# A change to a kernel

A Trainium2 kernel in Tile. Each change is traced through the code before it is run; then its result is given, and at the end why.

## The reference

~~~python
import jax, jax.numpy as jnp
from jax import lax
import numpy as np
D_MODEL = 1024
BATCH = 1
SEQ = 1024
DEPTH = 1
N_HEADS = 8
HEAD_DIM = 64
ATTN_WIDTH = N_HEADS * HEAD_DIM
IDX_HEADS = 8
IDX_DIM = 64
TOPK_MAX = 256
Q_BLOCK = 128
POOL_WINDOWS = (2, 4, 8, 16)
POOL_GROUPS = len(POOL_WINDOWS)
POOL_GROUP_DIM = 128
POOL_WIDTH = POOL_GROUPS * POOL_GROUP_DIM
D_FF = 2816
ROPE_THETA = 10000.0
EPS = 1e-6
SPLITS = (ATTN_WIDTH, HEAD_DIM, HEAD_DIM, IDX_HEADS * IDX_DIM, IDX_DIM, IDX_HEADS,
          POOL_WIDTH, D_MODEL, D_MODEL)
D_IN = sum(SPLITS)
SPLIT_POINTS = [int(c) for c in np.cumsum(SPLITS)[:-1]]
kernel_name = "hybrid_dsa_pool_macaron_block"
def rms_norm(x, g):
    xf = x.astype(jnp.float32)
    y = xf * lax.rsqrt(jnp.mean(xf * xf, axis=-1, keepdims=True) + EPS)
    return (y * g.astype(jnp.float32)).astype(x.dtype)
def rope_tables(positions, dim):
    inv_freq = ROPE_THETA ** (-jnp.arange(0, dim, 2, dtype=jnp.float32) / dim)
    ang = positions.astype(jnp.float32)[..., None] * inv_freq
    return jnp.cos(ang), jnp.sin(ang)
def apply_rope(x, cos, sin):
    xf = x.astype(jnp.float32)
    half = xf.shape[-1] // 2
    x1, x2 = xf[..., :half], xf[..., half:]
    return jnp.concatenate([x1 * cos - x2 * sin, x2 * cos + x1 * sin], axis=-1).astype(x.dtype)
def swiglu(h, w1, w3, w2):
    return (jax.nn.silu(h @ w1) * (h @ w3)) @ w2
def dsa_attention(q, k, v, qi, ki, wi, topk):
    B, S = q.shape[0], q.shape[1]
    n_blocks = S // Q_BLOCK
    scale = HEAD_DIM ** -0.5
    idx_scale = (IDX_DIM ** -0.5) * (IDX_HEADS ** -0.5)
    key_pos = jnp.arange(S)
    gather = jax.vmap(lambda t, i: t[i])
    def block(bi):
        start = bi * Q_BLOCK
        qb = lax.dynamic_slice_in_dim(q, start, Q_BLOCK, axis=1)
        qib = lax.dynamic_slice_in_dim(qi, start, Q_BLOCK, axis=1)
        wib = lax.dynamic_slice_in_dim(wi, start, Q_BLOCK, axis=1)
        qpos = start + jnp.arange(Q_BLOCK)
        causal = key_pos[None, :] <= qpos[:, None]
        dots = jnp.einsum('bqhd,bsd->bqhs', qib, ki).astype(jnp.float32)
        score = jnp.einsum('bqhs,bqh->bqs', jax.nn.relu(dots), wib.astype(jnp.float32)) * idx_scale
        score = jnp.where(causal[None], score, -jnp.inf)
        _, sel = lax.top_k(score, topk)
        valid = sel <= qpos[None, :, None]
        ks = gather(k, sel)
        vs = gather(v, sel)
        logits = jnp.einsum('bqhd,bqkd->bqhk', qb, ks).astype(jnp.float32) * scale
        logits = jnp.where(valid[:, :, None, :], logits, -jnp.inf)
        p = jax.nn.softmax(logits, axis=-1).astype(v.dtype)
        return jnp.einsum('bqhk,bqkd->bqhd', p, vs)
    out = lax.map(block, jnp.arange(n_blocks))
    return out.transpose(1, 0, 2, 3, 4).reshape(B, S, N_HEADS * HEAD_DIM)
def multiscale_pool(u, w, b, scale):
    B, S = u.shape[0], u.shape[1]
    ug = u.reshape(B, S, POOL_GROUPS, POOL_GROUP_DIM)
    count_base = jnp.arange(1, S + 1, dtype=jnp.float32)[None, :, None]
    outs = []
    for g, win in enumerate(POOL_WINDOWS):
        xg = ug[:, :, g].astype(jnp.float32)
        c = jnp.cumsum(xg, axis=1)
        lag = jnp.pad(c[:, :-win], ((0, 0), (win, 0), (0, 0)))
        mean = (c - lag) / jnp.minimum(count_base, float(win))
        outs.append(mean - xg)
    pooled = jnp.stack(outs, axis=2).astype(u.dtype)
    mixed = jnp.einsum('bsgc,gcd->bsgd', pooled, w) + b
    return mixed.reshape(B, S, POOL_WIDTH) * scale
def setup_inputs(seed: int = 0) -> dict:
    key = jax.random.key(seed)
    ks = jax.random.split(key, 24)
    L = DEPTH
    f32 = jnp.float32
    def nrm(k, shape, fan_in):
        return jax.random.normal(k, shape, f32) * (fan_in ** -0.5)
    def gain(k, shape):
        return 1.0 + 0.02 * jax.random.normal(k, shape, f32)
    return {
        "x": jax.random.normal(ks[0], (BATCH, SEQ, D_MODEL), f32),
        "positions": jnp.broadcast_to(jnp.arange(SEQ, dtype=jnp.int32), (BATCH, SEQ)),
        "ffn1_norm": gain(ks[1], (L, D_MODEL)),
        "ffn1_w1": nrm(ks[2], (L, D_MODEL, D_FF), D_MODEL),
        "ffn1_w3": nrm(ks[3], (L, D_MODEL, D_FF), D_MODEL),
        "ffn1_w2": nrm(ks[4], (L, D_FF, D_MODEL), D_FF),
        "mix_norm": gain(ks[5], (L, D_MODEL)),
        "w_in": nrm(ks[6], (L, D_MODEL, D_IN), D_MODEL),
        "q_norm": gain(ks[7], (L, HEAD_DIM)),
        "k_norm": gain(ks[8], (L, HEAD_DIM)),
        "pool_w": nrm(ks[9], (L, POOL_GROUPS, POOL_GROUP_DIM, POOL_GROUP_DIM), POOL_GROUP_DIM),
        "pool_b": 0.02 * jax.random.normal(ks[10], (L, POOL_GROUPS, POOL_GROUP_DIM), f32),
        "pool_scale": gain(ks[11], (L, POOL_WIDTH)),
        "proj_attn": nrm(ks[12], (L, ATTN_WIDTH, D_MODEL), ATTN_WIDTH),
        "proj_pool": nrm(ks[13], (L, POOL_WIDTH, D_MODEL), POOL_WIDTH),
        "w_out": nrm(ks[14], (L, D_MODEL, D_MODEL), D_MODEL),
        "ffn2_norm": gain(ks[15], (L, D_MODEL)),
        "ffn2_w1": nrm(ks[16], (L, D_MODEL, D_FF), D_MODEL),
        "ffn2_w3": nrm(ks[17], (L, D_MODEL, D_FF), D_MODEL),
        "ffn2_w2": nrm(ks[18], (L, D_FF, D_MODEL), D_FF),
    }
def reference(x, positions, ffn1_norm, ffn1_w1, ffn1_w3, ffn1_w2, mix_norm, w_in, q_norm, k_norm,
              pool_w, pool_b, pool_scale, proj_attn, proj_pool, w_out,
              ffn2_norm, ffn2_w1, ffn2_w3, ffn2_w2):
    B, S = x.shape[0], x.shape[1]
    topk = min(TOPK_MAX, S // 4)
    cos, sin = rope_tables(positions, HEAD_DIM)
    cos_h, sin_h = cos[:, :, None, :], sin[:, :, None, :]
    for l in range(DEPTH):
        x = x + 0.5 * swiglu(rms_norm(x, ffn1_norm[l]), ffn1_w1[l], ffn1_w3[l], ffn1_w2[l])
        h = rms_norm(x, mix_norm[l])
        z = h @ w_in[l]
        q, k, v, qi, ki, wi, u, g_attn, g_pool = jnp.split(z, SPLIT_POINTS, axis=-1)
        q = apply_rope(rms_norm(q.reshape(B, S, N_HEADS, HEAD_DIM), q_norm[l]), cos_h, sin_h)
        k = apply_rope(rms_norm(k, k_norm[l]), cos, sin)
        qi = apply_rope(qi.reshape(B, S, IDX_HEADS, IDX_DIM), cos_h, sin_h)
        ki = apply_rope(ki, cos, sin)
        y_attn = dsa_attention(q, k, v, qi, ki, wi, topk)
        y_pool = multiscale_pool(u, pool_w[l], pool_b[l], pool_scale[l])
        merged = (jax.nn.sigmoid(g_attn) * (y_attn @ proj_attn[l])
                  + jax.nn.sigmoid(g_pool) * (y_pool @ proj_pool[l]))
        x = x + merged @ w_out[l]
        x = x + 0.5 * swiglu(rms_norm(x, ffn2_norm[l]), ffn2_w1[l], ffn2_w3[l], ffn2_w2[l])
    return x
_drawn_inputs = setup_inputs
def setup_inputs(seed=0):
    import zlib
    import numpy as np
    out = dict(_drawn_inputs(seed))
    spreads = {}
    factors = {'ffn1_norm': 5.604,
     'mix_norm': 4.856,
     'q_norm': 8.0,
     'k_norm': 8.0,
     'pool_b': 5.43,
     'pool_scale': 6.535,
     'ffn2_norm': 7.906}
    for name, (base, spread) in spreads.items():
        noise = np.random.default_rng([zlib.crc32(name.encode()), seed]).standard_normal(out[name].shape)
        drawn = base * np.exp(spread * noise) if base else spread * noise
        out[name] = __import__('jax').numpy.asarray(drawn.astype(out[name].dtype))
    for name, factor in factors.items():
        out[name] = (out[name] * factor).astype(out[name].dtype)
    return out
~~~

## The kernel

This version passes the check below. Parts that the changes do not touch are left out, as marked.

~~~python
import concourse.bass as bass
import concourse.tile as tile
from concourse import mybir
from concourse.masks import make_identity
F32 = mybir.dt.float32
F32R = mybir.dt.float32r
I32 = mybir.dt.int32
F16 = mybir.dt.float16
AF = mybir.ActivationFunctionType
OP = mybir.AluOpType
AX = mybir.AxisListType
S = 1024
D = 1024
FF = 2816
NB = S // 128
ND = D // 128
NF = FF // 128
NPAIR = NF // 2
H = 8
HD = 64
TOPK = 256
C_Q, C_K, C_V, C_QI, C_KI, C_WI, C_U, C_GA, C_GP = 0, 512, 576, 640, 1152, 1216, 1224, 1736, 2760
WINDOWS = (2, 4, 8, 16)
EPS = 1e-6
IDX_SCALE = (64.0 ** -0.5) * (8.0 ** -0.5)
BIG = 1e30
ROUND = 12582912.0
INV_FREQ = [1.0, 0.7498942017555237, 0.5623413324356079, 0.4216965138912201, 0.3162277638912201,
            0.23713737726211548, 0.17782793939113617, 0.1333521455526352, 0.10000000149011612,
            0.0749894231557846, 0.05623413249850273, 0.04216964915394783, 0.03162277489900589,
            0.023713737726211548, 0.017782794311642647, 0.013335213996469975, 0.009999999776482582,
            0.007498942315578461, 0.005623413249850273, 0.0042169648222625256, 0.003162277629598975,
            0.0023713738191872835, 0.0017782794311642647, 0.0013335214462131262, 0.0010000000474974513,
            0.0007498941849917173, 0.000562341301701963, 0.0004216965171508491, 0.0003162277571391314,
            0.00023713737027719617, 0.00017782794020604342, 0.0001333521504420787]
TWO_PI_PIECES = []
_rest = 0x6487ED5110B4611A62633145C06E0E69
# ... lines 38 to 43 left out
def rr(ap):
    return ap.bitcast(F32R)
class Block:
    F_END = 71
    R_END = 136
    def __init__(self, tc, ins, out):
        self.tc, self.nc = tc, tc.nc
        self.i, self.out = ins, out
        self.pe_t = self.dv_t = 0.0
        self.bg = None
        self.nps = 0
        self.open = ()
    def cut(self, arena, end, kib, shape):
        n = 1
        for s in shape:
            n *= s
        o = int(round(kib * 256))
        assert o + n <= end * 256, (kib, shape)
        ap = arena[:, o:o + n]
        if len(shape) > 1:
            names = "abcd"[:len(shape)]
            ap = ap.rearrange(f"p ({' '.join(names)}) -> p {' '.join(names)}", **dict(zip(names, shape)))
        return ap
    def f(self, kib, *shape):
        return self.cut(self.fa, self.F_END, kib, shape)
    def r(self, kib, *shape):
        return self.cut(self.ra, self.R_END, kib, shape)
    def ps(self):
        while self.nps % 4 in self.open:
            self.nps += 1
        t = self.psum[:, self.nps % 4]
        self.nps += 1
        return t
    def mm(self, out, lhsT, rhs, start, stop):
        self.nc.tensor.matmul(out, rr(lhsT), rr(rhs), start=start, stop=stop)
        self.pe_t += max(108.0, rhs.free_size() * 0.4219)
    def tp(self, out, in_):
        self.nc.tensor.transpose(out, in_, self.ident)
        self.pe_t += 109.0
    def dve(self, n, fn, *a, **k):
        self.pump()
        self.dv_t = max(self.dv_t, self.pe_t) + 80.0 + 1.06 * n
        fn(*a, **k)
    def pump(self):
        while self.bg is not None and self.dv_t < self.pe_t:
            self.bg_step()
    def bg_step(self):
        c = next(self.bg, None)
        if c is None:
            self.bg = None
        else:
            self.dv_t += c
    def split(self, hi, lo, src, lo_on="dve"):
        nc = self.nc
        nc.scalar.copy(rr(hi), src)
        if lo_on == "dve":
            self.dve(src.free_size(), nc.vector.tensor_tensor, rr(lo), src, hi, op=OP.subtract)
        else:
            nc.gpsimd.tensor_tensor(rr(lo), src, hi, op=OP.subtract)
    def rsqrt(self, y, v, t):
        V = self.nc.vector
        V.tensor_scalar(t.bitcast(I32), v.bitcast(I32), 1, None, op0=OP.logical_shift_right)
        V.tensor_scalar(y.bitcast(I32), t.bitcast(I32), -1.0, float(0x5F3759DF), op0=OP.mult, op1=OP.add)
        for _ in range(3):
            V.tensor_tensor(t, y, y, op=OP.mult)
            V.tensor_tensor(t, t, v, op=OP.mult)
            V.tensor_scalar(t, t, -0.5, 1.5, op0=OP.mult, op1=OP.add)
            V.tensor_tensor(y, y, t, op=OP.mult)
        self.dv_t += 900
    def constants(self):
        nc = self.nc
        self.ident = self.f(0, 128)
        self.cos = self.f(0.5, 8, 64)
        self.sin = self.f(2.5, 8, 64)
        self.st = self.f(4.5, 128)
        self.cols = self.f(5.0, 128)
        self.inv = self.f(5.5, 32)
        self.cnt = self.f(5.625, 16)
        self.wi = self.f(5.6875, 64)
        self.state = self.f(70, 256)
        make_identity(nc, self.ident)
        for j, v in enumerate(INV_FREQ):
            nc.gpsimd.memset(self.inv[:, j:j + 1], v)
        for j in range(16):
            nc.gpsimd.memset(self.cnt[:, j:j + 1], float(j + 1))
        nc.vector.reciprocal(self.cnt, self.cnt)
    def small_inputs(self):
        nc = self.nc
# ... lines 132 to 136 left out
        nc.scalar.dma_start(rows[64:68, :], self.i["pool_scale"][0].rearrange("(g p) -> g p", p=128))
        nc.vector.tensor_copy(rows[0:8, :], pos.bitcast(I32)[0:8, :])
        t = self.ps()
        self.tp(t[:, 0, 0:128], rows)
        nc.vector.tensor_copy(self.cols, t[:, 0, 0:128])
        self.pool_b = self.cols[:, 32:36]
        self.pool_s = self.cols[:, 64:68]
    def rope_tables(self):
        nc = self.nc
        V = nc.vector
        ang, k, kh = (self.f(67 + j, 8, 32) for j in range(3))
        for b in range(NB):
            V.tensor_scalar(ang[:, b], self.inv, self.cols[:, b:b + 1], None, op0=OP.mult)
        V.tensor_scalar(k, ang, 0.15915494309189535, ROUND, op0=OP.mult, op1=OP.add)
        V.tensor_scalar(k, k, -ROUND, None, op0=OP.add)
        V.tensor_scalar(kh, k, 1.0 / 2048, ROUND, op0=OP.mult, op1=OP.add)
        V.tensor_scalar(kh, kh, -ROUND, 2048.0, op0=OP.add, op1=OP.mult)
        V.tensor_tensor(k, k, kh, op=OP.subtract)
        p = TWO_PI_PIECES
        for q, c in ((kh, p[0]), (kh, p[1]), (k, p[0]), (kh, p[2]), (k, p[1]), (kh, p[3]), (k, p[2]), (k, p[3])):
            V.scalar_tensor_tensor(ang, q, -c, ang, op0=OP.mult, op1=OP.add)
        V.tensor_scalar(ang, ang, 3.1415925, -3.1415925, op0=OP.min, op1=OP.max)
        V.scalar_tensor_tensor(k, ang, -1.0, ang, op0=OP.mult, op1=OP.max)
        V.tensor_scalar(k, k, -1.0, 1.5707963267948966, op0=OP.mult, op1=OP.add)
        A = nc.scalar
        A.activation(self.sin[:, :, 32:64], ang, AF.Sin)
        A.activation(self.cos[:, :, 0:32], k, AF.Sin)
        A.copy(self.cos[:, :, 32:64], self.cos[:, :, 0:32])
        A.mul(self.sin[:, :, 0:32], self.sin[:, :, 32:64], -1.0)
    def norm_square(self, b, hnat):
        self.nc.scalar.activation(hnat, self.X[:, b], AF.Square, accum_out=self.st[:, b:b + 1])
    def norm_stats(self, b, n):
        ss, y, t = (self.st[:, 8 * j + b:8 * j + b + n] for j in range(3))
        self.dve(0, self.nc.vector.tensor_scalar, ss, ss, 1.0 / D, EPS, op0=OP.mult, op1=OP.add)
        self.rsqrt(y, ss, t)
    def norm_scale(self, b, gain, hnat, both=True):
        nc = self.nc
        x, y = self.X[:, b], self.st[:, 8 + b:9 + b]
        if both and b % 2:
            nc.scalar.activation(hnat, x, AF.Copy, scale=y)
            nc.gpsimd.tensor_tensor(hnat, hnat, gain, op=OP.mult)
        else:
            self.dve(1024, nc.vector.scalar_tensor_tensor, hnat, x, y, gain, op0=OP.mult, op1=OP.mult)
    def norm_front(self, b, gain, hnat):
        self.norm_square(b, hnat)
        self.norm_stats(b, 1)
        self.norm_scale(b, gain, hnat)
    def norm_back(self, b, hnat):
        nc = self.nc
        t = self.ps()
        tt = t.rearrange("p a (c n) -> p (a c) n", n=128)
        for c in range(ND):
            self.tp(tt[:, c], hnat[:, c * 128:(c + 1) * 128])
        hi, lo = (self.H[:, j, :, b * 128:(b + 1) * 128] for j in range(2))
        nc.scalar.copy(rr(hi), tt)
        self.dve(1024, nc.vector.tensor_tensor, rr(lo), tt, hi, op=OP.subtract)
    def gain_row(self, dst, src):
        self.nc.scalar.dma_start(dst, src.to_broadcast([128, D]))
    def wide(self, z, whi, wlo, src, n, cols=((0, 512), (512, 1024))):
        zf = z.rearrange("p a n -> p (a n)")
        for c in range(n):
            for j, (w, s) in enumerate(((whi, 0), (whi, 1), (wlo, 0))):
                for a, b in cols:
                    self.mm(zf[:, a:b], w[:, c], src(s, c)[:, a:b], start=(c == 0 and j == 0),
                            stop=(c == n - 1 and j == 2))
    def h(self, s, c):
        return self.H[:, s, c]
    def down(self, b, acts, ws, scale):
        y = self.ps()
        last = len(acts) - 1
        for k, (a, w) in enumerate(zip(acts, ws)):
            for j, (s, t) in enumerate(((0, 0), (0, 1), (1, 0))):
                for n in range(2):
                    self.mm(y[:, n], a[:, s, b * 128:(b + 1) * 128], w[:, t, n * 512:(n + 1) * 512],
                            start=(k == 0 and j == 0), stop=(k == last and j == 2))
        x = self.X[:, b]
        self.dve(1024, self.nc.vector.scalar_tensor_tensor, x, y.rearrange("p a n -> p (a n)"), scale, x, op0=OP.mult,
                 op1=OP.add)
    def ffn(self, w1, w3, w2, begin, start, hooks, last):
        nc = self.nc
# ... lines 217 to 220 left out
        at = [self.r(o, 2, 1024) for o in (112, 120, 128)]
# ... lines 222 to 225 left out
        def load13(p, j):
            if p < NPAIR:
                nc.sync.dma_start(raw[j], w13[j][:, :, p * 256:(p + 1) * 256])
        def load2(p):
            if p < NPAIR:
                nc.sync.dma_start(w2raw, w2v[:, 2 * p:2 * p + 2, :])
        def split13(u):
            if u < nu:
                p, q = divmod(u, 4)
                f, j = divmod(q, 2)
                s = spl[u % 4]
                self.split(s[:, 0], s[:, 1], raw[j][:, :, f * 128:(f + 1) * 128])
                if f == 1:
                    load13(p + 1, j)
        def split2(p):
            for f in range(2):
                self.split(w2s[f][:, 0], w2s[f][:, 1], w2raw[:, f])
            load2(p + 1)
        def finish(f, z1, z3):
            a = at[f % 3]
            nc.scalar.activation(tmp, z1.rearrange("p a n -> p (a n)"), AF.Silu)
            self.dve(1024, nc.vector.tensor_tensor, tmp, z3.rearrange("p a n -> p (a n)"), tmp, op=OP.mult)
            self.split(a[:, 0], a[:, 1], tmp)
        def pair_down(p, b):
            self.down(b, [at[(2 * p + f) % 3] for f in range(2)], w2s, 0.5)
# ... lines 251 to 257 left out
                    def quarter(z, k, q):
                        self.wide(z, spl[k][:, 0], spl[k][:, 1], self.h, ND, ((q * 256, q * 256 + 256),))
# ... lines 260 to 290 left out
    def rope(self, E, out, x, n, b, t1, t2):
        c = self.cos[:, b].unsqueeze(1).to_broadcast([128, n, 64])
        s0 = self.sin[:, b, 0:32].unsqueeze(1).to_broadcast([128, n, 32])
        s1 = self.sin[:, b, 32:64].unsqueeze(1).to_broadcast([128, n, 32])
        E.tensor_tensor(t1, x, c, op=OP.mult)
        E.tensor_tensor(t2[:, :, 0:32], x[:, :, 32:64], s0, op=OP.mult)
        E.tensor_tensor(t2[:, :, 32:64], x[:, :, 0:32], s1, op=OP.mult)
        E.tensor_tensor(out, t1, t2, op=OP.add)
    def narrow(self, b, parts, n, which=(0, 1)):
        t = self.ps()
        for c in range(ND):
            h = [self.H[:, s, c, b * 128:(b + 1) * 128] for s in range(2)]
            for j, (s, w) in enumerate(((0, 0), (0, 1), (1, 0))):
                for k in which:
                    self.mm(t[:, k, 0:n], h[s], parts[k][w](c), start=(c == 0 and j == 0), stop=(c == ND - 1 and j == 2))
        return t
    def ab_places(self):
        self.abraw = [self.fa[:, 38 * 256 + k * 2336:38 * 256 + (k + 1) * 2336].rearrange("p (c e) -> p c e", e=292)
                      for k in range(2)]
        o = 64 * 256
        t = [self.ra[:, o + k * 2336:o + (k + 1) * 2336].rearrange("p (c e) -> p c e", e=292) for k in range(3)]
        b0 = self.ra[:, o + 3 * 2336:o + 3 * 2336 + 1168].rearrange("p (c e) -> p c e", e=292)
        b1 = self.r(120, 4, 292)
        self.ab_tiles = (t, b0, b1)
        whole = lambda x: lambda c: x[:, c]
        self.ab = [[whole(t[0]), whole(t[1])], [whole(t[2]), lambda c: b0[:, c] if c < 4 else b1[:, c - 4]]]
    def ab_split(self, step):
        t, b0, b1 = self.ab_tiles
        nc, raw = self.nc, self.abraw
        if step == 0:
            nc.scalar.copy(rr(t[0]), raw[0])
        elif step == 1:
            nc.gpsimd.tensor_tensor(rr(t[1]), raw[0], t[0], op=OP.subtract)
        else:
            nc.scalar.copy(rr(t[2]), raw[1])
            nc.gpsimd.tensor_tensor(rr(b0), raw[1][:, 0:4], t[2][:, 0:4], op=OP.subtract)
            nc.gpsimd.tensor_tensor(rr(b1), raw[1][:, 4:8], t[2][:, 4:8], op=OP.subtract)
    def mix(self, nback):
        nc = self.nc
        A, V, P = nc.scalar, nc.vector, nc.gpsimd
# ... lines 331 to 343 left out
        Wk = f(22.5, 1024)
# ... lines 345 to 351 left out
        def load_pair(j):
            if j < 10:
                nc.sync.dma_start(raws[j % 2], winv[:, :, cols20[2 * j]:cols20[2 * j] + 256])
        def split_unit(u):
            if u < 20:
                k = u % 2
                s = ring[u % 3]
                self.split(s[:, 0], s[:, 1], raws[(u // 2) % 2][:, :, k * 128:(k + 1) * 128], "pool")
                if k == 1:
                    load_pair(u // 2 + 2)
        def unit(u):
            z = self.ps()
            s = ring[u % 3]
            self.wide(z, s[:, 0], s[:, 1], self.h, ND)
            return flat(z)
        def idx_cols(b):
            return self.narrow(b, self.ab, 292, which=(0, 1) if b >= 2 else (1,))
        def idx_take(b, t):
            z = zab[b % 2]
            if b >= 2:
                A.copy(z.rearrange("p (a n) -> p a n", a=2), t[:, :, 0:292])
                A.activation(self.wi[:, b * 8:b * 8 + 8], z[:, 576:584], AF.Copy, scale=IDX_SCALE)
            else:
                A.copy(z[:, 292:584], t[:, 1, 0:292])
        def idx_front(b):
            z = zab[b % 2]
            h0 = 0 if b >= 2 else 8
            n = 9 - h0
            z3 = z[:, h0 * 64:576].rearrange("p (h d) -> p h d", d=64)
            self.rope(P if b >= 2 else V, rt1[:, 0:n], z3, n, b, rt1[:, 0:n], rt2[:, 0:n])
            if b >= 2:
                A.copy(rr(qn[:, 0:8, 0]), rt1[:, 0:8])
                self.dve(512, V.tensor_tensor, qn[:, 0:8, 1], rt1[:, 0:8], qn[:, 0:8, 0], op=OP.subtract)
            kk = rt1[:, n - 1:n].to_broadcast([128, 2, 64])
            A.copy(rr(qn[:, 8]), kk)
            self.dve(128, V.tensor_tensor, qn[:, 9], kk, qn[:, 8], op=OP.subtract)
        def idx_turn(b):
            if b >= 2:
                t = self.ps().rearrange("p a (c n) -> p (a c) n", n=128)
                for h in range(8):
                    self.tp(t[:, h], flat(qn[:, h]))
                A.copy(rr(qiS[b % 2]), t)
            t = self.ps()
            for j in range(2):
                self.tp(t[:, 0, j * 128:(j + 1) * 128], flat(qn[:, 8 + j]))
            A.copy(rr(kiS[:, :, b * 128:(b + 1) * 128]), t[:, 0, 0:256].rearrange("p (a n) -> p a n", a=2))
        def idx_scores(b):
            L = (b + 1) * 128
# ... lines 400 to 417 left out
        st = self.state
        def cells(j, g):
            return st[:, 6 * j + 3 * g:6 * j + 3 * g + 3]
# ... lines 421 to 426 left out
            def count(g, thr, op):
                for k, b in enumerate(groups[g]):
                    V.tensor_scalar(junk[0][:, 0:n_of(b)], Ss[b], one(thr, k) if thr is not None else 0.0, None, op0=op,
                                    op1=OP.add, accum_out=one(cnt(g), k))
                    yield cost(b)
# ... lines 432 to 441 left out
            def take(g, bit):
                if g == 0:
                    V.tensor_tensor(acc(g).bitcast(I32), cnt(g), c0, op=OP.is_ge)
                else:
                    V.tensor_scalar(acc(g).bitcast(I32), cnt(g), TOPK - 0.5, None, op0=OP.is_ge)
                V.tensor_scalar(acc(g).bitcast(I32), acc(g).bitcast(I32), bit, None, op0=OP.logical_shift_left)
                V.tensor_tensor(key(g).bitcast(I32), key(g).bitcast(I32), acc(g).bitcast(I32), op=OP.bitwise_or)
            def candidate(g, bit):
                V.tensor_scalar(cand(g).bitcast(I32), key(g).bitcast(I32), 1 << bit, None, op0=OP.bitwise_or)
                V.tensor_tensor(cand(g).bitcast(I32), cand(g).bitcast(I32), (up(0) if g == 0 else flip(1)).bitcast(I32),
                                op=OP.bitwise_xor)
# ... lines 453 to 497 left out
        ppraw = [f(30.5, 4, 256)] + [f(58, 4, 256)] * 3
        pps = [r(132, 2, 4, 128), r(128, 2, 4, 128)]
# ... lines 500 to 518 left out
        def pool_out(g):
            z = self.ps()
            self.wide(z, pws[:, 0, g:g + 1], pws[:, 1, g:g + 1], lambda s, c: pooled[g % 2][:, s], 1)
            y = u32[g % 2]
            self.dve(1024, V.tensor_scalar, y, flat(z), self.pool_b[:, g:g + 1], self.pool_s[:, g:g + 1], op0=OP.add,
                     op1=OP.mult)
            self.split(ypool[g][:, 0], ypool[g][:, 1], y)
        def load_pp(j):
            if j < 4:
                nc.sync.dma_start(ppraw[j], ppv[:, :, j * 256:(j + 1) * 256])
        def gate_out(e, z, buf):
            A.activation(buf, z, AF.Sigmoid)
            nc.scalar.dma_start(self.d_gate[e], buf)
            self.pump()
        for b in range(NB):
            t = idx_cols(b)
            idx_take(b, t)
            nback(b)
            if b == 2:
                load_pair(0)
                nc.sync.dma_start(pwraw, i["pool_w"][0].rearrange("g c d -> c g d"))
            if b >= 4:
                idx_scores(b - 2)
# ... lines 542 to 551 left out
        split_unit(1)
        idx_scores(NB - 2)
        idx_turn(NB - 1)
        A.copy(u32[0], unit(0))
        split_unit(2)
        idx_scores(NB - 1)
        self.split(pws[:, 0], pws[:, 1], pwraw, "pool")
        window(0)
        self.bg = topk()
        def next_unit(u):
            z = unit(u)
            split_unit(u + 2)
            return z
        A.copy(u32[1], next_unit(1))
        window(1)
        load_pp(0)
        gate_out(0, next_unit(2), early)
        gate_out(1, next_unit(3), early)
        pool_out(0)
        A.copy(u32[0], next_unit(4))
        window(2)
        pool_out(1)
        A.copy(u32[1], next_unit(5))
        window(3)
        gate_out(2, next_unit(6), early)
        pool_out(2)
        gate_out(3, next_unit(7), early)
        pool_out(3)
        rawCD = [f(26.5, 8, 320), f(38, 8, 320)]
        cd = [[r(80, 8, 320), r(90, 8, 320)], [r(100, 8, 320), r(120, 8, 320)]]
        held = None
        for e in range(8):
            A.activation(sg, next_unit(8 + e), AF.Sigmoid)
            if held is not None:
                nc.scalar.dma_start(self.d_pool[held], stage[held % 2])
            pp = pps[e % 2]
            k = e % 2
            self.split(pp[:, 0], pp[:, 1], ppraw[e // 2][:, :, k * 128:k * 128 + 128], "pool")
            if e == 0 or k == 1 and e > 1:
                load_pp(e // 2 + 1)
            z2 = self.ps()
            self.wide(z2, pp[:, 0], pp[:, 1], lambda s, c: ypool[c][:, s], 4)
            self.dve(1024, V.tensor_tensor, stage[e % 2], flat(z2), sg, op=OP.mult)
            held = e
            if e == 4:
                nc.sync.dma_start(rawCD[0], winv[:, :, 0:320])
        for e in range(4, 8):
            z = next_unit(12 + e)
            if e == 4:
                nc.scalar.dma_start(self.d_pool[held], stage[held % 2])
                self.split(cd[0][0], cd[0][1], rawCD[0], "pool")
            gate_out(e, z, stage[e % 2])
            if e == 5:
                nc.sync.dma_start(rawCD[1], winv[:, :, 320:640])
            if e == 6:
                self.split(cd[1][0], cd[1][1], rawCD[1], "pool")
        cdp = [[(lambda x: lambda c: x[:, c])(x) for x in p] for p in cd]
        qnat = f(38, 8, 8, 64)
        kS = r(64, 2, 1024)
        vS = r(72, 8, 2, 64)
        zcd = [f(54, 640), f(56.5, 640)]
        sets = [tuple(f(59.25 + 2.25 * j, 9, 64) for j in range(3)), tuple(f(26.5 + 2.25 * j, 9, 64) for j in range(3))]
        khl = [f(68, 2, 2, 64), f(69, 2, 2, 64)]
        gq = f(67.25, 64)
        gk = f(67.5, 64)
        nc.sync.dma_start(gq, i["q_norm"].to_broadcast([128, 64]))
        nc.sync.dma_start(gk, i["k_norm"].to_broadcast([128, 64]))
        def qkv_front(b, t):
            z = zcd[b % 2]
            y, t1, t2 = sets[b % 2]
            A.copy(z.rearrange("p (a n) -> p a n", a=2), t[:, :, 0:320])
            z3 = z[:, 0:576].rearrange("p (h d) -> p h d", d=64)
            A.activation(t1, z3, AF.Square)
            ss, yv, tv = (self.st[:, 72 + 9 * j:81 + 9 * j] for j in range(3))
            self.dve(576, V.tensor_reduce, ss, t1, op=OP.add, axis=AX.X)
            V.tensor_scalar(ss, ss, 1.0 / HD, EPS, op0=OP.mult, op1=OP.add)
            self.rsqrt(yv, ss, tv)
            self.dve(576, V.tensor_tensor, y, z3, yv.unsqueeze(2).to_broadcast([128, 9, 64]), op=OP.mult)
            self.dve(512, V.tensor_tensor, y[:, 0:8], y[:, 0:8], gq.unsqueeze(1).to_broadcast([128, 8, 64]), op=OP.mult)
            self.dve(64, V.tensor_tensor, y[:, 8], y[:, 8], gk, op=OP.mult)
            self.rope(V, t1, y, 9, b, t1, t2)
            self.dv_t += 2000
            A.mul(qnat[:, b], t1[:, 0:8], -0.125)
            kk = t1[:, 8:9].to_broadcast([128, 2, 64])
            kb = khl[b % 2]
            A.copy(rr(kb[:, 0]), kk)
            P.tensor_tensor(kb[:, 1], kk, kb[:, 0], op=OP.subtract)
            self.split(vS[:, b, 0], vS[:, b, 1], z[:, 576:640], "pool")
        def qkv_turn(b):
            t = self.ps()
            for j in range(2):
                self.tp(t[:, 0, j * 128:(j + 1) * 128], flat(khl[b % 2][:, j]))
            A.copy(rr(kS[:, :, b * 128:(b + 1) * 128]), t[:, 0, 0:256].rearrange("p (a n) -> p a n", a=2))
        for b in range(NB):
            t = self.narrow(b, cdp, 320)
            if b > 1:
                qkv_turn(b - 2)
            qkv_front(b, t)
            self.pump()
        yT = r(0, 2, 4, 1024)
        pT = [r(32, 2, 8, 2, 128), r(48, 2, 8, 2, 128)]
        lbuf = [f(o, 1024) for o in (58, 62, 54, 66)]
        qS = [r(76, 8, 128), r(80, 8, 128)]
        qhl = f(33, 8, 2, 64)
        ybuf = f(30.5, 4, 128)
        ybot = f(32.5, 128)
        pav = i["proj_attn"][0].rearrange("(c p) e -> p c e", p=128)
        paraw = [f(26.5, 4, 256), f(62, 4, 256), f(66, 4, 256), f(62, 4, 256)]
        pas = [r(o, 2, 4, 128) for o in (84, 88, 92)]
        nc.sync.dma_start(paraw[0], pav[:, :, 0:256])
        def split_pa(e):
            if e < 8:
                p = pas[e % 3]
                k = e % 2
                self.split(p[:, 0], p[:, 1], paraw[e // 2][:, :, k * 128:k * 128 + 128], "pool")
        def q_split(b):
            self.split(qhl[:, :, 0], qhl[:, :, 1], qnat[:, b], "pool")
        def q_turn(b):
            t = self.ps().rearrange("p a (c n) -> p (a c) n", n=128)
            for h in range(8):
                self.tp(t[:, h], flat(qhl[:, h]))
            A.copy(rr(qS[b % 2]), t)
        def logits(s):
            b, h = divmod(s, 8)
            L = (b + 1) * 128
            if b >= 2 and h == 0:
                while b not in done:
                    self.bg_step()
            t = self.ps()
            for j in range(2):
                for n in range(0, L, 512):
                    w = min(512, L - n)
                    self.mm(t[:, n // 512, 0:w], qS[b % 2][:, h], kS[:, j, n:n + w], start=(j == 0), stop=(j == 1))
            p = lbuf[s % 4][:, 0:L]
            o = 100 + 4 * (s % 4)
            mx, sm = self.st[:, o:o + 1], self.st[:, o + 1:o + 2]
            bias = Ss[b] if b >= 2 else tri[:, 128 * (1 - b):256]
            self.dve(L, V.tensor_tensor_reduce, out=p, in0=flat(t)[:, 0:L], in1=bias, op0=OP.add, op1=OP.min, scale=1.0,
                     scalar=3e38, accum_out=mx)
            A.activation(p, p, AF.Exp, bias=mx, scale=-1.0, accum_out=sm)
            V.reciprocal(sm, sm)
            P.tensor_scalar(p, p, sm, 1.0, op0=OP.mult, op1=OP.mult)
        def turn(s):
            b, h = divmod(s, 8)
            p = lbuf[s % 4]
            dst = pT[(s // 2) % 2]
            t = self.ps().rearrange("p a (c n) -> p (a c) n", n=128)
            for c in range(b + 1):
                self.tp(t[:, c], p[:, c * 128:(c + 1) * 128])
            hi, lo = (dst[:, j, 0:b + 1, h % 2] for j in range(2))
            A.copy(rr(hi), t[:, 0:b + 1])
            self.dve((b + 1) * 128, V.tensor_tensor, rr(lo), t[:, 0:b + 1], hi, op=OP.subtract)
        def mixv(s):
            b, h = divmod(s, 8)
            src = pT[(s // 2) % 2]
            o = self.ps()[:, 0, 0:256]
            for c in range(b + 1):
                for j in range(2):
                    self.mm(o, flat(vS[:, c]), flat(src[:, j, c]), start=(c == 0 and j == 0), stop=(c == b and j == 1))
            hp = h // 2
            for k in range(2):
                rows = slice(64 * k, 64 * k + 64)
                A.copy(ybot[rows], o[64:128, 128 * k:128 * k + 128])
                self.dve(128, V.tensor_tensor, ybuf[rows, hp], o[0:64, 128 * k:128 * k + 128], ybot[rows], op=OP.add)
            if hp == 3:
                self.split(yT[:, 0, :, b * 128:(b + 1) * 128], yT[:, 1, :, b * 128:(b + 1) * 128], ybuf, "pool")
        steps = NB * H
        q_split(0)
        q_turn(0)
        qkv_turn(NB - 2)
        for s in range(steps + 4):
            if s < steps:
                if s // 8 + 1 < NB:
                    if s % 8 == 0:
                        q_split(s // 8 + 1)
                    if s % 8 == 4:
                        q_turn(s // 8 + 1)
                logits(s)
            if s == 2:
                qkv_turn(NB - 1)
            if 2 <= s < steps + 2:
                turn(s - 2)
            if s >= 4 and s % 2 == 0:
                mixv(s - 3)
            if s in (40, 44):
                split_pa((s - 40) // 4)
        self.bg = None
        wos = [r(o, 2, 1024) for o in (96, 104)]
        mg = [r(o, 2, 1024) for o in (112, 120, 128)]
        gate = [f(38, 1024), f(42, 1024)]
        pool = [f(46, 1024), f(50, 1024)]
        woraw = f(54, 2, 1024)
        wov = i["w_out"][0].rearrange("(e p) d -> p e d", p=128)
        def load_stage(e):
            if e < 8:
                nc.sync.dma_start(gate[e % 2], self.d_gate[e])
                nc.sync.dma_start(pool[e % 2], self.d_pool[e])
        def load_pa(j):
            nc.sync.dma_start(paraw[j], pav[:, :, j * 256:(j + 1) * 256])
        load_stage(0)
        load_stage(1)
        load_pa(1)
        nc.sync.dma_start(woraw, wov[:, 0:2])
        load_pa(2)
        for b in range(NB):
            nc.sync.dma_start(self.X[:, b], self.d_x[b])
        for e in range(8):
            z = self.ps()
            self.wide(z, pas[e % 3][:, 0], pas[e % 3][:, 1], lambda s, c: yT[:, s, c], 4)
            split_pa(e + 2)
            if e == 3:
                load_pa(3)
            ga = gate[e % 2]
            self.dve(1024, V.tensor_tensor, ga, flat(z), ga, op=OP.mult)
            P.tensor_tensor(ga, ga, pool[e % 2], op=OP.add)
            self.split(mg[e % 3][:, 0], mg[e % 3][:, 1], ga)
            load_stage(e + 2)
            if e % 2 == 0:
                if e > 0:
                    for b in range(NB):
                        self.down(b, [mg[(e - 2) % 3], mg[(e - 1) % 3]], wos, 1.0)
                for k in range(2):
                    self.split(wos[k][:, 0], wos[k][:, 1], woraw[:, k])
                if e < 6:
                    nc.sync.dma_start(woraw, wov[:, e + 2:e + 4])
        return lambda b: self.down(b, [mg[6 % 3], mg[7 % 3]], wos, 1.0)
    def run(self):
        tc, nc, i = self.tc, self.nc, self.i
        with tc.tile_pool(name="arena", bufs=1) as pool, \
                tc.tile_pool(name="acc", bufs=1, space=bass.MemoryType.PSUM) as pp, \
                tc.tile_pool(name="spill", bufs=1, space=bass.MemoryType.DRAM) as dr:
            self.fa = pool.tile([128, self.F_END * 256], F32, name="fa")
            self.ra = pool.tile([128, self.R_END * 256], F32, name="ra")
            self.psum = pp.tile([128, 4, 2, 512], F32, name="psum")
            self.d_x = dr.tile([8, 128, 1024], F32, name="d_x")
            self.d_pool = dr.tile([8, 128, 1024], F32, name="d_pool")
            self.d_gate = dr.tile([8, 128, 1024], F32, name="d_gate")
# ... lines 789 to 792 left out
            winv = i["w_in"][0].rearrange("(c p) e -> p c e", p=128)
            gain = self.f(66, 1024)
            hn = [self.f(o, 1024) for o in (54, 58, 62)]
            hm = [self.f(o, 1024) for o in (38, 42, 62)]
            self.ab_places()
            def pair(b, h):
                self.norm_square(b, h[b % 3])
                self.norm_square(b + 1, h[b % 3])
                self.norm_stats(b, 2)
                self.norm_scale(b, gain, h[b % 3])
            def odd(b, h):
                self.norm_scale(b, gain, h[b % 3])
            def back(b, h):
                self.norm_back(b, h[b % 3])
            def after_sum(b, h):
                if b == 1:
                    pair(0, h)
                    odd(1, h)
                if b == 3:
                    pair(2, h)
                if b == 4:
                    back(0, h)
                    back(1, h)
                    odd(3, h)
                if b == 5:
                    pair(4, h)
                if b == 6:
                    back(2, h)
                    back(3, h)
                    odd(5, h)
                if b == 7:
                    pair(6, h)
            def after_all(k, h):
                back(2 * k, h)
                back(2 * k + 1, h)
                if k == 2:
                    odd(7, h)
            def begin1(load13, split13):
                for b in range(2):
                    nc.sync.dma_start(self.X[:, b], xv[b])
                self.gain_row(gain, i["ffn1_norm"])
                load13(0, 0)
                for b in range(2, 4):
                    nc.sync.dma_start(self.X[:, b], xv[b])
                load13(0, 1)
                for b in range(4, 8):
                    nc.sync.dma_start(self.X[:, b], xv[b])
                self.constants()
                pair(0, hn)
                odd(1, hn)
                split13(0)
                pair(2, hn)
            def start1(q):
                back(2 * q, hn)
                back(2 * q + 1, hn)
                if q < 3:
                    odd(2 * q + 3, hn)
                if q < 2:
                    pair(2 * q + 4, hn)
            def hooks1(u, *a):
                if u == 2:
                    self.small_inputs()
                if u == 4:
                    self.rope_tables()
                if u == 4 * NPAIR - 4:
                    nc.sync.dma_start(self.abraw[0], winv[:, :, 640:932])
                if u == 4 * NPAIR - 3:
                    self.ab_split(0)
                if u == "down" and a[0] == NPAIR - 1:
                    nc.sync.dma_start(self.abraw[1], winv[:, :, 932:1224])
                    self.gain_row(gain, i["mix_norm"])
                if u == 4 * NPAIR - 2:
                    self.ab_split(1)
                if u == 4 * NPAIR - 1:
                    self.ab_split(2)
            def last1(b):
                after_sum(b, hm)
                if b % 2:
                    for k in (b - 1, b):
                        nc.scalar.dma_start(self.d_x[k], self.X[:, k])
            self.ffn(i["ffn1_w1"][0], i["ffn1_w3"][0], i["ffn1_w2"][0], begin1, start1, hooks1, last1)
            def nback(b):
                if b in (0, 2):
                    after_all(2 + b // 2, hm)
            last_down = self.mix(nback)
            def begin2(load13, split13):
                load13(0, 0)
                load13(0, 1)
                self.gain_row(gain, i["ffn2_norm"])
                for b in range(NB):
                    last_down(b)
                    if b == 0:
                        split13(0)
                    after_sum(b, hn)
            def start2(q):
                if q in (1, 3):
                    after_all(2 + q // 2, hn)
            def last2(b):
                nc.sync.dma_start(ov[b], self.X[:, b])
            self.ffn(i["ffn2_w1"][0], i["ffn2_w3"][0], i["ffn2_w2"][0], begin2, start2, lambda *a: None, last2)
_INS = ["x", "positions", "ffn1_norm", "ffn1_w1", "ffn1_w3", "ffn1_w2", "mix_norm", "w_in", "q_norm", "k_norm",
        "pool_w", "pool_b", "pool_scale", "proj_attn", "proj_pool", "w_out", "ffn2_norm", "ffn2_w1", "ffn2_w3",
        "ffn2_w2"]
def kernel(**inputs):
# ... lines 897 to 901 left out
    for name in _INS:
        a = _np.ascontiguousarray(inputs[name])
        arrays[f"in_{name}_dram"] = a
        args[name] = nc.dram_tensor(f"in_{name}_dram", a.shape, mybir.dt.from_np(a.dtype), kind="ExternalInput").ap()
    out = nc.dram_tensor("out_0_dram", (1, S, D), F32, kind="ExternalOutput").ap()
# ... lines 907 to 911 left out
~~~

## The check

Each version is built for the chip and then run in the instruction-level simulator with its race detector on. The run must end, and the outputs must be finite and agree with the reference within bounds. A version can fail by a data race, a semaphore race, a deadlock, NaN or inf, wrong values, a read of memory that it has not written, or a refusal by the build. The simulator fills memory that was never written with NaN and refuses most reads of bytes that still belong to an earlier tile. Tile gives a tile its slot at its first write; tiles of one tag take their slots in the order in which the code first writes them, while other ready work may be reordered; a deadlock over slots is found when the kernel is built.

## Change 1, to the kernel above

~~~diff
--- before.py
+++ after.py
@@ -25,6 +25,7 @@
 IDX_SCALE = (64.0 ** -0.5) * (8.0 ** -0.5)
 BIG = 1e30
 ROUND = 12582912.0
+NEWTON = -8192.0
 INV_FREQ = [1.0, 0.7498942017555237, 0.5623413324356079, 0.4216965138912201, 0.3162277638912201,
             0.23713737726211548, 0.17782793939113617, 0.1333521455526352, 0.10000000149011612,
             0.0749894231557846, 0.05623413249850273, 0.04216964915394783, 0.03162277489900589,
@@ -100,16 +101,18 @@
             self.dve(src.free_size(), nc.vector.tensor_tensor, rr(lo), src, hi, op=OP.subtract)
         else:
             nc.gpsimd.tensor_tensor(rr(lo), src, hi, op=OP.subtract)
-    def rsqrt(self, y, v, t):
+    def rsqrt_guess(self, y, v, t):
         V = self.nc.vector
         V.tensor_scalar(t.bitcast(I32), v.bitcast(I32), 1, None, op0=OP.logical_shift_right)
         V.tensor_scalar(y.bitcast(I32), t.bitcast(I32), -1.0, float(0x5F3759DF), op0=OP.mult, op1=OP.add)
-        for _ in range(3):
+    def rsqrt(self, y, v, t):
+        V = self.nc.vector
+        self.rsqrt_guess(y, v, t)
+        for c in (3.0, 12.0, 768.0):
             V.tensor_tensor(t, y, y, op=OP.mult)
             V.tensor_tensor(t, t, v, op=OP.mult)
-            V.tensor_scalar(t, t, -0.5, 1.5, op0=OP.mult, op1=OP.add)
-            V.tensor_tensor(y, y, t, op=OP.mult)
-        self.dv_t += 900
+            V.scalar_tensor_tensor(y, t, c, y, op0=OP.subtract, op1=OP.mult)
+        self.dv_t += 2200
     def constants(self):
         nc = self.nc
         self.ident = self.f(0, 128)
@@ -166,9 +169,17 @@
     def norm_square(self, b, hnat):
         self.nc.scalar.activation(hnat, self.X[:, b], AF.Square, accum_out=self.st[:, b:b + 1])
     def norm_stats(self, b, n):
+        V = self.nc.vector
+        col = lambda j: [self.st[:, 8 * j + k:8 * j + k + 1] for k in range(b, b + n)]
         ss, y, t = (self.st[:, 8 * j + b:8 * j + b + n] for j in range(3))
-        self.dve(0, self.nc.vector.tensor_scalar, ss, ss, 1.0 / D, EPS, op0=OP.mult, op1=OP.add)
-        self.rsqrt(y, ss, t)
+        self.dve(0, V.tensor_scalar, ss, ss, 1.0 / D, EPS, op0=OP.mult, op1=OP.add)
+        self.rsqrt_guess(y, ss, t)
+        for c in (3.0, 12.0, 768.0):
+            for yy, vv, tt in zip(col(1), col(0), col(2)):
+                V.scalar_tensor_tensor(tt, yy, yy, vv, op0=OP.mult, op1=OP.mult)
+            for yy, tt in zip(col(1), col(2)):
+                V.scalar_tensor_tensor(yy, tt, c, yy, op0=OP.subtract, op1=OP.mult)
+        self.dv_t += 1800
     def norm_scale(self, b, gain, hnat, both=True):
         nc = self.nc
         x, y = self.X[:, b], self.st[:, 8 + b:9 + b]
@@ -190,8 +201,9 @@
         hi, lo = (self.H[:, j, :, b * 128:(b + 1) * 128] for j in range(2))
         nc.scalar.copy(rr(hi), tt)
         self.dve(1024, nc.vector.tensor_tensor, rr(lo), tt, hi, op=OP.subtract)
-    def gain_row(self, dst, src):
-        self.nc.scalar.dma_start(dst, src.to_broadcast([128, D]))
+    def gain_row(self, dst, src, queue):
+        queue.dma_start(dst, src.to_broadcast([128, D]))
+        self.nc.vector.tensor_scalar(dst, dst, 1.0 / NEWTON, None, op0=OP.mult)
     def wide(self, z, whi, wlo, src, n, cols=((0, 512), (512, 1024))):
         zf = z.rearrange("p a n -> p (a n)")
         for c in range(n):
@@ -580,22 +592,27 @@
         rawCD = [f(26.5, 8, 320), f(38, 8, 320)]
         cd = [[r(80, 8, 320), r(90, 8, 320)], [r(100, 8, 320), r(120, 8, 320)]]
         held = None
+        def split_pp(e):
+            if e < 8:
+                pp = pps[e % 2]
+                k = e % 2
+                self.split(pp[:, 0], pp[:, 1], ppraw[e // 2][:, :, k * 128:k * 128 + 128], "pool")
+                if e == 0 or k == 1 and e > 1:
+                    load_pp(e // 2 + 1)
+        split_pp(0)
         for e in range(8):
+            split_pp(e + 1)
             A.activation(sg, next_unit(8 + e), AF.Sigmoid)
             if held is not None:
                 nc.scalar.dma_start(self.d_pool[held], stage[held % 2])
             pp = pps[e % 2]
-            k = e % 2
-            self.split(pp[:, 0], pp[:, 1], ppraw[e // 2][:, :, k * 128:k * 128 + 128], "pool")
-            if e == 0 or k == 1 and e > 1:
-                load_pp(e // 2 + 1)
             z2 = self.ps()
             self.wide(z2, pp[:, 0], pp[:, 1], lambda s, c: ypool[c][:, s], 4)
             self.dve(1024, V.tensor_tensor, stage[e % 2], flat(z2), sg, op=OP.mult)
             held = e
             if e == 4:
                 nc.sync.dma_start(rawCD[0], winv[:, :, 0:320])
-        for e in range(4, 8):
+        for e in range(4, 7):
             z = next_unit(12 + e)
             if e == 4:
                 nc.scalar.dma_start(self.d_pool[held], stage[held % 2])
@@ -607,7 +624,7 @@
                 self.split(cd[1][0], cd[1][1], rawCD[1], "pool")
         cdp = [[(lambda x: lambda c: x[:, c])(x) for x in p] for p in cd]
         qnat = f(38, 8, 8, 64)
-        kS = r(64, 2, 1024)
+        kS = r(112, 2, 1024)
         vS = r(72, 8, 2, 64)
         zcd = [f(54, 640), f(56.5, 640)]
         sets = [tuple(f(59.25 + 2.25 * j, 9, 64) for j in range(3)), tuple(f(26.5 + 2.25 * j, 9, 64) for j in range(3))]
@@ -616,6 +633,8 @@
         gk = f(67.5, 64)
         nc.sync.dma_start(gq, i["q_norm"].to_broadcast([128, 64]))
         nc.sync.dma_start(gk, i["k_norm"].to_broadcast([128, 64]))
+        for g_ in (gq, gk):
+            V.tensor_scalar(g_, g_, 1.0 / NEWTON, None, op0=OP.mult)
         def qkv_front(b, t):
             z = zcd[b % 2]
             y, t1, t2 = sets[b % 2]
@@ -642,15 +661,9 @@
             for j in range(2):
                 self.tp(t[:, 0, j * 128:(j + 1) * 128], flat(khl[b % 2][:, j]))
             A.copy(rr(kS[:, :, b * 128:(b + 1) * 128]), t[:, 0, 0:256].rearrange("p (a n) -> p a n", a=2))
-        for b in range(NB):
-            t = self.narrow(b, cdp, 320)
-            if b > 1:
-                qkv_turn(b - 2)
-            qkv_front(b, t)
-            self.pump()
         yT = r(0, 2, 4, 1024)
         pT = [r(32, 2, 8, 2, 128), r(48, 2, 8, 2, 128)]
-        lbuf = [f(o, 1024) for o in (58, 62, 54, 66)]
+        lbuf = [f(o, 1024) for o in (62, 58, 54, 66)]
         qS = [r(76, 8, 128), r(80, 8, 128)]
         qhl = f(33, 8, 2, 64)
         ybuf = f(30.5, 4, 128)
@@ -658,7 +671,6 @@
         pav = i["proj_attn"][0].rearrange("(c p) e -> p c e", p=128)
         paraw = [f(26.5, 4, 256), f(62, 4, 256), f(66, 4, 256), f(62, 4, 256)]
         pas = [r(o, 2, 4, 128) for o in (84, 88, 92)]
-        nc.sync.dma_start(paraw[0], pav[:, :, 0:256])
         def split_pa(e):
             if e < 8:
                 p = pas[e % 3]
@@ -716,10 +728,23 @@
             if hp == 3:
                 self.split(yT[:, 0, :, b * 128:(b + 1) * 128], yT[:, 1, :, b * 128:(b + 1) * 128], ybuf, "pool")
         steps = NB * H
-        q_split(0)
-        q_turn(0)
+        for b in range(NB):
+            t = self.narrow(b, cdp, 320)
+            if b > 1:
+                qkv_turn(b - 2)
+            if b == 4:
+                q_turn(0)
+            qkv_front(b, t)
+            if b == 2:
+                q_split(0)
+            self.pump()
         qkv_turn(NB - 2)
-        for s in range(steps + 4):
+        while self.bg is not None:
+            self.bg_step()
+        gate_out(7, unit(19), Wk)
+        qkv_turn(NB - 1)
+        nc.sync.dma_start(paraw[0], pav[:, :, 0:256])
+        for s in range(steps + 6):
             if s < steps:
                 if s // 8 + 1 < NB:
                     if s % 8 == 0:
@@ -727,12 +752,10 @@
                     if s % 8 == 4:
                         q_turn(s // 8 + 1)
                 logits(s)
-            if s == 2:
-                qkv_turn(NB - 1)
-            if 2 <= s < steps + 2:
-                turn(s - 2)
-            if s >= 4 and s % 2 == 0:
-                mixv(s - 3)
+            if s >= 6 and s % 2 == 0:
+                mixv(s - 5)
+            if 3 <= s < steps + 3:
+                turn(s - 3)
             if s in (40, 44):
                 split_pa((s - 40) // 4)
         self.bg = None
@@ -800,8 +823,8 @@
                 self.norm_square(b + 1, h[b % 3])
                 self.norm_stats(b, 2)
                 self.norm_scale(b, gain, h[b % 3])
-            def odd(b, h):
-                self.norm_scale(b, gain, h[b % 3])
+            def odd(b, h, both=True):
+                self.norm_scale(b, gain, h[b % 3], both)
             def back(b, h):
                 self.norm_back(b, h[b % 3])
             def after_sum(b, h):
@@ -830,7 +853,7 @@
             def begin1(load13, split13):
                 for b in range(2):
                     nc.sync.dma_start(self.X[:, b], xv[b])
-                self.gain_row(gain, i["ffn1_norm"])
+                self.gain_row(gain, i["ffn1_norm"], nc.sync)
                 load13(0, 0)
                 for b in range(2, 4):
                     nc.sync.dma_start(self.X[:, b], xv[b])
@@ -839,7 +862,7 @@
                     nc.sync.dma_start(self.X[:, b], xv[b])
                 self.constants()
                 pair(0, hn)
-                odd(1, hn)
+                odd(1, hn, False)
                 split13(0)
                 pair(2, hn)
             def start1(q):
@@ -860,7 +883,7 @@
                     self.ab_split(0)
                 if u == "down" and a[0] == NPAIR - 1:
                     nc.sync.dma_start(self.abraw[1], winv[:, :, 932:1224])
-                    self.gain_row(gain, i["mix_norm"])
+                    self.gain_row(gain, i["mix_norm"], nc.scalar)
                 if u == 4 * NPAIR - 2:
                     self.ab_split(1)
                 if u == 4 * NPAIR - 1:
@@ -878,7 +901,7 @@
             def begin2(load13, split13):
                 load13(0, 0)
                 load13(0, 1)
-                self.gain_row(gain, i["ffn2_norm"])
+                self.gain_row(gain, i["ffn2_norm"], nc.scalar)
                 for b in range(NB):
                     last_down(b)
                     if b == 0:
~~~

### Trace

1. The diff, in order.
- `NEWTON = -8192.0`: a new constant.
- `rsqrt_guess`/`rsqrt`: the Newton step becomes `y = (t - c) * y` with c = 3, 12, 768, on columns of `st`.
- `norm_stats`: the same on single columns of `st`, 0..23.
- `gain_row`: takes a queue and scales its row in place (arena `fa`, 66..70 KiB).
- `split_pp`: the splits into `pps` (`ra` 128..136) move one trip earlier, with their `load_pp`.
- `range(4, 7)`: gate unit 19 leaves the loop.
- `kS`: from `ra` 64 to `ra` 112..120. `gq`, `gk`: scaled by 1/NEWTON.
- The qkv loop moves below the definitions; `q_split(0)` now runs at b = 2, `q_turn(0)` at b = 4. `lbuf` is reordered; the `paraw[0]` load moves later.
- After the loop: the top-k is drained, `gate_out(7, unit(19), Wk)` (`fa` 22.5..26.5), `qkv_turn(NB - 1)`.
- Softmax loop: turn lag 3, mixv lag 5, `steps + 6` trips.
- `odd(1, hn, False)`, and the queue arguments of three `gain_row` calls.

2. Is -8192 the right factor? The true step is y' = -0.5·y·(v·y² - 3). With c = 3, Y1 = -2·y1. Then t = 4·v·y1², so Y1·(t - 12) = -8·y1·(v·y1² - 3) = 16·y2. Then t = 256·v·y2², and 16·y2·(t - 768) = 4096·y2·(v·y2² - 3) = -8192·y3. The consumers are the three gain rows and `gq`, `gk`, all multiplied by 1/NEWTON. In `qkv_front`, `y` takes `yv`, then heads 0..7 take `gq` and head 8 takes `gk`. The factor cancels everywhere it is printed.

3. Are the new instructions legal? `V.scalar_tensor_tensor(tt, yy, yy, vv, ...)` uses a [128, 1] fp32 operand as pointer scalar, which the Trainium skill allows on the Vector engine (VectorE page), and computes y·y·v. All operands start at partition 0, so no quadrant mismatch arises. `(tt - c) * yy` writes over its own second input, element for element. Same-engine read-after-write waits come from Tile. This closes.

4. `gain_row`: the DMA writes `dst`, the Vector op rewrites it, and `norm_scale` reads it later in program order. Tile orders these three over the same bytes, whichever queue is used. `odd(1, hn, False)` computes (x·y)·gain, the same product by the other branch.

5. `split_pp`. Before the loop, `split_pp(0)` fills `pps[0]` from `ppraw[0]` and issues `load_pp(1)`. Trip 0 runs `split_pp(1)` from the second half of `ppraw[0]`, a separate buffer at 30.5..34.5. Trip 2 runs `split_pp(3)` and then `load_pp(2)` over 58..62, after both halves of `ppraw[1]` have been read. Trip 4 runs `split_pp(5)`, then `load_pp(3)`; trip 6 runs `split_pp(7)`, whose `load_pp(4)` does nothing. `pps[(e+1)%2]` was last read by the matmuls of trip e-1. The indices agree. The other occupants of these places at that time are partly in lines left out.

6. Unit 19. `next_unit(17)` runs `split_unit(19)` into `ring[1]`; `unit(19)` reads it and `H` after the qkv loop. `H` at `ra` 0..64 is overwritten only by `yT` and `pT`, written later. The addresses of `ring` are left out, so whether `ring[1]` is clear of `vS` (72..76), `kS` (112..120) and `cd` cannot be read. `kS` at 112..120 overlaps neither `cd[1][0]` (100..110) nor `cd[1][1]` (120..130).

7. `Wk` as gate buffer: the drain `while self.bg is not None` finishes the top-k before the sigmoid writes 22.5..26.5. The DMA to `d_gate[7]` precedes `load_stage(7)` in program order. The bytes are apart from `paraw[0]` (26.5..30.5).

8. The moved query split. At b = 2, after `qkv_front(2)`, `q_split(0)` writes `qhl`; at b = 4 `q_turn(0)` reads it, before `qkv_front(4)`. Between them runs all of `qkv_front(3)`. Does it write anything of `qhl`?
- `qhl = f(33, 8, 2, 64)`: words 33·256 = 8448 to 9472. Head 0's hi part, `qhl[:, 0, 0]`, is words 8448..8511.
- For b = 3, `sets[1]` is `f(26.5 + 2.25 * j, 9, 64)`: j = 0 covers words 6784..7359, j = 1 covers 7360..7935, j = 2 covers 7936..8511.
- So `t2` of `sets[1]` ends at word 8511, and `t2[:, 8]` is exactly words 8448..8511.

9. Is `t2[:, 8]` really written? `self.rope(V, t1, y, 9, b, t1, t2)` passes n = 9 and writes `t2[:, :, 0:32]` and `t2[:, :, 32:64]` over all nine heads. Head 8 is k. At b = 3, therefore, the 64 words of block 0's head 0 hi query are replaced by the sin-weighted half-swapped k row of block 3. Nothing rewrites them before `q_turn(0)`: `q_split(1)` comes only at s = 0.

10. Could ordering hide it? Tile keeps the write-after-write and read-after-write order on these bytes: `q_split(0)`, then rope of b = 3, then the transpose of `q_turn(0)`. The clobber is ordered, hence no race, and occurs on every schedule. The bytes are written data of the same tile `fa`, so neither an unwritten read nor a stale-tile refusal arises. Before the change `q_split(0)` followed the whole loop, with `sets` dead.

11. Effect. `qS[0][:, 0]` is built from the wrong hi rows on its first 64 rows and the correct small lo rows on the other 64. `logits(0)` multiplies both by `kS`. The true query carries a factor -0.125 that the intruding row lacks, and the gains near 8 make these logits large and the softmax sharp. Queries 1..127 of head 0 therefore choose different keys; query 0 has one causal key and is unaffected. Values stay finite: the min reduction and `bias=mx, scale=-1.0` keep exp at or below 1, with a sum of at least 1. The error passes through `proj_attn`, `w_out` and the second ffn, far above the rounding of the hi/lo arithmetic.

12. The softmax lags. At s = 6, `mixv(1)` reads `pT[0]`, filled by `turn(0)` and `turn(1)` at s = 3, 4; `turn(4)` refills it at s = 7. `logits(s)` writes `lbuf[s%4]`, last read by `turn(s-4)` in the preceding trip. The last turn is 63 at s = 66 and the last mixv is 63 at s = 68, inside 70 trips. `qkv_turn(7)` reads `khl[1]` (69..70) before `lbuf[3]` (66..70) is written. `narrow` at b = 4 holds one PSUM slot while two more are taken, out of four. These close.

13. Weighing: the certain fault is the 64-word overlap of `qhl` with `t2` of `sets[1]` at b = 3, ordered and finite. The unseen `ring` addresses remain open but would at worst add more wrong values. The forecast is a run that ends with finite outputs, wrong mainly in the first 128 rows; the residual doubt is the width of the bounds.

Verdict before the run: it gives wrong values (chance of passing: 5 in 100).

### Result

The version gave wrong values.

~~~text
output 0 (1, 1024, 1024): relative error 3.162e-02 (under 2e-2 is asked for); farthest at (0, 31, 871): 19.921552658081055 for 33.96238708496094
~~~

## Trying a fix

Steps 8 to 11 found it: rope at b = 3 overwrites the head 0 hi query in `qhl`, so block 0 is wrong. The message fits: 3.162e-02 against 2e-2, farthest at (0, 31, 871), with row 31 in block 0, 19.921552658081055 for 33.96238708496094. The split must follow `qkv_front(3)`.

~~~diff
--- before.py
+++ after.py
@@ -736,5 +736,5 @@
                 q_turn(0)
             qkv_front(b, t)
-            if b == 2:
+            if b == 3:
                 q_split(0)
             self.pump()
~~~

With the split after `qkv_front(3)`, the rope's use of `t2` is over, and `q_turn(0)` reads `qhl` before `qkv_front(5)` uses `sets[1]` again; `qkv_front(4)` uses `sets[0]`. Tile orders the overlapping accesses. No place or PSUM count changes, and `qnat[:, 0]` is long written. The remaining risk is a second wrong value hidden by the first, likeliest around the unseen `ring` places during the delayed `unit(19)`. Chance of passing: 92 in 100.

The patched version passed the check.

The pass confirms that splitting after `qkv_front(3)` cures the fault in the simulator; the patched version was not run on a chip. The early split and turn stay; the split gives up one block of distance from `q_turn(0)`. "The split must follow `qkv_front(3)`" is too strong: it holds only while `q_turn(0)` stays after `qkv_front(3)` and `qhl` and `t2` of `sets[1]` share words. Separating the two buffers, or putting `q_turn(0)` between the split at b = 2 and `qkv_front(3)`, would also keep the value.

## Why change 1 failed

The deciding rule is one live value per word between producer and consumer. It comes from the code's hand-cut offsets: Tile orders accesses to the shared bytes but does not preserve a value that the program overwrites. Before the change, `q_split(0)` followed the whole qkv loop, when the scratch sets were dead. A chip would do the same overwrite and give wrong values (not run).

The trace in hindsight. Steps 8 and 9 decided it, and both hold: the b = 3 rope runs between the split and the transpose, on words that both use. Step 11's chain to the output is consistent with the reported row, though one row does not show that the other blocks were right. Steps 5 and 6 left occupants open because lines are left out (`ring` in particular). The patched version keeps the code that both steps describe, so its pass settles those doubts for the simulator. Step 13's doubt about the bounds was settled by the failing result.

To carry over. When a producer is moved into an earlier loop over hand-cut arena offsets, list every buffer written between its new place and its consumer, in words, including the last slice of the alternate-parity scratch set, and compare each with the words the producer fills. Check too that the producer's own earlier write falls on no value that is still to be read.
